# A change to a kernel

A Trainium2 kernel in raw Bass. Each change is traced through the code before it is run; then its result is given, and at the end why.

## The inputs

From the reference program:

~~~python
D_MODEL = 1024
BATCH = 1
SEQ = 256
DEPTH = 1
D_FF = 2816
PLE_DIM = 256
HG_HEADS = 4
HG_KDIM = 128
HG_VDIM = 128
HG_FDIM = HG_HEADS * HG_KDIM
HG_WIDTH = HG_HEADS * HG_VDIM
CHUNK = 64
MLA_HEADS = 4
Q_LORA = 256
KV_LORA = 128
NOPE_DIM = 128
ROPE_DIM = 64
V_DIM = 128
QK_DIM = NOPE_DIM + ROPE_DIM
MLA_WIDTH = MLA_HEADS * V_DIM
QBLOCK = 128
ROPE_THETA = 10000.0
MIX_WIDTH = HG_WIDTH + MLA_WIDTH
IN_SIZES = (HG_FDIM, HG_FDIM, HG_WIDTH, HG_WIDTH, Q_LORA, KV_LORA, ROPE_DIM)
IN_WIDTH = sum(IN_SIZES)
EPS = 1e-6
POOL_GROUPS = 4
POOL_WINDOWS = (2, 4, 8, 16)
POOL_GROUP_W = 128
POOL_W = POOL_GROUPS * POOL_GROUP_W
POOL_OUT_GROUP_W = D_MODEL // POOL_GROUPS
ATTN_HEADS = 16
HEAD_DIM = 64
ATTN_W = ATTN_HEADS * HEAD_DIM
Q_BLOCK = 128
N_BRANCH = 2
IN_W = POOL_W + 3 * ATTN_W + ATTN_HEADS + N_BRANCH * D_MODEL
PEER_HEADS = 8
N_KEYS = 128
N_EXPERTS = N_KEYS * N_KEYS
PEER_HALF = 128
PEER_KEY_DIM = 2 * PEER_HALF
PEER_TOPK = 16
TOK_CHUNK = 128
N_MOD = 6
def setup_inputs(seed=0):
    out = dict(first_inputs(seed))
    for name, value in second_inputs(seed + 1).items():
        if name != "x":
            out[name + "_2"] = value
    return out
def setup_inputs(seed=0):
    import zlib
    import numpy as np
    out = dict(_drawn_inputs(seed))
    spreads = {}
    factors = {'ln_ffn1': 4.16,
     'ln_mix': 2.889,
     'hg_out_norm': 4.942,
     'q_a_norm': 8.0,
     'kv_a_norm': 7.815,
     'ln_ffn2': 5.098,
     'ln_ple': 64.0,
     'norm1_g_2': 4.739,
     'pool_scale_2': 6.008,
     'norm2_g_2': 31.832,
     'final_g_2': 7.905}
    for name, (base, spread) in spreads.items():
        noise = np.random.default_rng([zlib.crc32(name.encode()), seed]).standard_normal(out[name].shape)
        drawn = base * np.exp(spread * noise) if base else spread * noise
        out[name] = __import__('jax').numpy.asarray(drawn.astype(out[name].dtype))
    for name, factor in factors.items():
        out[name] = (out[name] * factor).astype(out[name].dtype)
    return out
~~~

## The kernel

This version passes the check below. Parts that the changes do not touch are left out, as marked.

~~~python
from contextlib import ExitStack
import numpy as np
import concourse.bass as bass
from concourse import mybir
P = 128
T = 256
TB = T // P
D = 1024
C = D // P
FF = 2816
FC = FF // P
FB = FF // T
HH = 4
ROPE = 64
QK = 128 + ROPE
AH = 16
AD = 64
PH = 8
NK = 128
TK = 16
EPS = 1e-6
# ... lines 22 to 27 stand in the diff
RV = 8
UB = 4
UNITS = PH * TB
ARENA = 20400
AHEAD = 2
F32 = mybir.dt.float32
I32 = mybir.dt.int32
U32 = mybir.dt.uint32
ALU = mybir.AluOpType
# ... lines 37 to 44 stand in the diff
S_FFN2 = S_OUT + 4
S_DOWN2 = S_FFN2 + 2 * FB
S_PLE = S_DOWN2 + C
S_IN2 = S_PLE + 4
N_IN2 = 22
S_OUT2 = S_IN2 + N_IN2
S_PQ = S_OUT2 + 4
S_END = S_PQ + PH
def columns(widths):
    at, out = 0, {}
    for name, width in widths:
        out[name] = (at, at + width)
        at += width
    return out, at
VEC, N_VEC = columns([("ffn1", C), ("mix", C), ("ffn2", C), ("ple", C), ("final1", C), ("norm1", C),
                      ("norm2", C), ("pool_scale", C), ("hg_norm", HH), ("q_a", 2), ("kv_a", 1),
                      ("lb", 2 * HH), ("c", C), ("b_mod", 6 * C), ("b_f", 1)])
CON, N_CON = columns([("ident", P), ("swap", ROPE), ("causal", 2 * P), ("iota", TK), ("inv_freq", 1),
                      ("is_value", 1), ("not_value", 1), ("sel_q", AH), ("sel_k", AH)])
SMALL, N_SMALL = columns([("w_q_up", 2 * HH * QK), ("w_kv_up", HH * 2 * P), ("w_ple", 2 * D),
                          ("w_pool", 4 * T)])
class Chain:
    def __init__(self, eng, sem, apart):
        self.eng, self.sem, self.waited, self.n, self.turn = eng, sem, apart, 0, 0
# ... lines 69 to 74 left out
    def apart(self):
        self.eng.sem_inc(self.waited, 1)
    def loop(self, i, per):
        self.turn, self.start, self.per = i * per, self.n, per
    def end(self, turns):
        assert self.n - self.start == self.per, (self.n - self.start, self.per)
        self.n, self.turn = self.start + turns * self.per, 0
def program(nc, a, out):
    with ExitStack() as ctx:
        sems = {}
        def S(name):
            if name not in sems:
                sems[name] = ctx.enter_context(nc.semaphore(name))
            return sems[name]
        def sb(name, shape, dt=F32):
            return ctx.enter_context(nc.sbuf_tensor(name, shape, dt))
        ps = ctx.enter_context(nc.psum_tensor("ps", [P, 8, 512], F32))
        ring = sb("ring", [P, RING, SLOT22])
        vec = sb("vec", [P, N_VEC])
        con = sb("con", [P, N_CON])
        small = sb("small", [P, N_SMALL])
# ... lines 96 to 100 left out
        nrm = sb("nrm", [P, C, T])
        sq = sb("sq", [P, C, T])
        ones = sb("ones", [P, P])
# ... lines 104 to 108 left out
        mod = sb("mod", [P, 6 * C])
# ... lines 110 to 117 left out
        def carve(widths):
            at, views = 0, {}
            for name, width in widths:
                views[name] = arena[:, at:at + width]
                at += width
            assert at <= ARENA, at
            return views
        def heads(ap, n):
            return ap.rearrange("p (h t) -> p h t", h=n)
        def V(name, j=0, n=1):
            lo = VEC[name][0] + j
            return vec[:, lo:lo + n]
        def K(name, rows=P):
            lo, hi = CON[name]
            return con[0:rows, lo:hi]
        ident = K("ident")
        w_q_up = small[:, slice(*SMALL["w_q_up"])].rearrange("p (k n) -> p k n", k=2)
# ... lines 135 to 141 stand in the diff
                   ("qn", 1024), ("kn", 1024), ("va", 1024), ("pr", 1536), ("prT", 1536),
                   ("st", 64)])
        hq, hk, hqf = heads(m["q"], HH), heads(m["k"], HH), heads(m["qf"], HH)
        scT = m["sc"].rearrange("p (h b t) -> p h b t", h=HH, b=TB)
        sc7 = heads(m["sc7"], HH)
        hv = m["v"].rearrange("p (b n) -> p b n", b=TB)
        hg, ho = heads(m["g"], HH), heads(m["o"], HH)
        csq, osq, ostd = sq[:, 0:3, :], sq[:, 0:HH, :], sq[:, HH:C, :]
        cq, cqn = heads(m["cq"], 3), heads(m["cqn"], 3)
        xr, rot, rt = (heads(x, HH + 1) for x in (m["xr"], m["rot"], m["prT"][:, 0:(HH + 1) * T]))
        qn, kn = heads(m["qn"], HH), heads(m["kn"], HH)
        va = m["va"].rearrange("p (b n) -> p b n", b=TB)
        mixed = nrm
        s = carve([("qp", AH * T), ("kp", AH * T), ("v", TB * D), ("ga", C * T), ("gb", C * T),
                   ("pool", 4 * T), ("pr", 1536), ("prT", 1536), ("st", 64), ("f", 6 * T)])
        qp, kp = heads(s["qp"], AH), heads(s["kp"], AH)
        v2 = s["v"].rearrange("p (b n) -> p b n", b=TB)
        ga, gb, o2 = heads(s["ga"], C), heads(s["gb"], C), sq
        at = 0
        for name, groups in (("up", 4), ("s1", 4), ("s2", 3), ("s4", 2), ("s8", 1)):
            s[name] = small[:, at:at + groups * 272]
            at += groups * 272
        up, s1, s2, s4, s8 = (s[x].rearrange("p (g t) -> p g t", t=272) for x in ("up", "s1", "s2", "s4", "s8"))
        pooled = heads(s["pool"], 4)
        fl = heads(s["f"], 6)
        e = carve([("qT", 4 * T), ("U", RU * D), ("V", RV * D), ("junk", D), ("wk", 3 * 256), ("oh", 2 * 256), ("vals", UB * 64), ("sel", 32),
                   ("few", UB * 96)])
        qT = heads(e["qT"], 4)
        h2 = sq[:, :, :].rearrange("p c t -> p (c t)").rearrange("p (b n) -> p b n", b=TB)
        gtrow, fgrow = small[:, PH * 512:PH * 512 + D], lev_mask[:, :, :].rearrange("p l t -> p (l t)").bitcast(F32)
        gtb = inv_count[:, :, :].rearrange("p g t -> p (g t)").rearrange("p (c t) -> p c t", c=C)
        ubuf, vbuf = heads(e["U"], RU), heads(e["V"], RV)
        diag = nrm[:, :, :].rearrange("p c t -> p (c t)").rearrange("p (k t) -> p k t", k=TK)
        scores = small[:, 0:PH * 512].rearrange("p (h b n) -> p h b n", h=PH, b=TB)
        def pair(r):
            return ps[:, r, :].rearrange("p (t n) -> p t n", t=2)
        def slot8(r):
            return ring[:, r, 0:SLOT8].rearrange("p (k n) -> p k n", k=C)
        def slot22(r):
            return ring[:, r, :].rearrange("p (k n) -> p k n", k=FC)
        block = ctx.enter_context(nc.Block())
        @block.sync
        def _(sp):
            def load(src, at, slot, turn=0, free=True):
                r = slot % RING
# ... lines 187 to 194 stand in the diff
                    for j in range(RING):
                        load(src, i * RING + (at + j), slot + j, i * RING)
                for j in range(turns * RING, n):
# ... lines 198 to 206 stand in the diff
            stream(a["w22"], C, S_DOWN2, C)
            stream(a["w8"], at, S_PLE, S_END - S_PLE)
            for b in range(TB):
                sp.wait_ge(S("out_ready"), b + 1)
                sp.dma_start(out[b * P:(b + 1) * P, :], ubuf[:, b, :]).then_inc(S("stored"), 16)
            sp.wait_ge(S("stored"), 16 * TB)
        @block.tensor
        def _(pe):
            mm = nc.tensor.matmul
            def begin(slot, turn=0):
                pe.wait_ge(S(f"landed{slot % RING}"), turn * 4 + 16 * (slot // RING + 1))
                if slot >= RING:
                    pe.wait_ge(S("banks_freed"), turn + (slot - RING + 1))
            def features(slot, x, turn=0, n_at=None, tiles=((0, P), (P, P))):
                r = slot % RING
                begin(slot, turn)
                for t, (lo, width) in enumerate(tiles):
                    for k in range(C):
                        if n_at is not None and t == 0:
                            pe.wait_ge(S("normed"), n_at + k + 1)
                        last = mm(pair(r)[0:width, t, :], slot8(r)[:, k, lo:lo + width], x[:, k, :],
                                  start=(k == 0), stop=(k == C - 1))
                last.then_inc(S("slots_done"), 1)
            def tokens(slot, x):
                r = slot % RING
                begin(slot)
                for b in range(TB):
                    for k in range(C):
# ... lines 235 to 248 stand in the diff
                    pe.wait_ge(S("std_ready"), m)
# ... lines 250 to 256 stand in the diff
                    if j == 0:
                        pe.wait_ge(S("banks_freed"), slot)
                    for k in range(FC):
# ... lines 260 to 265 stand in the diff
                square_sum(m, C - 1)
            def residual(slot, x, m, extra=None):
                for j in range(4):
                    features(slot + j, x)
                    if extra:
                        extra(j)
# ... lines 272 to 285 left out
            def values(n, value, probs):
# ... lines 287 to 289 left out
                for b in range(TB):
                    for hd in range(4):
                        at = 512 + hd * T + b * P
                        last = nc.tensor.transpose(ps[:, 6 + b, hd * P:(hd + 1) * P], probs[:, at:at + P], ident)
                last.then_inc(S("probsT_ready"), 1)
                pe.wait_ge(S("probsT_copied"), n + 1)
                if n >= 1:
                    pe.wait_ge(S("attended_read"), n)
                for hd in range(4):
                    last = value(hd)
                last.then_inc(S("attended"), 1)
            pe.wait_ge(S("constants"), 2)
# ... lines 302 to 318 stand in the diff
                    pe.wait_ge(S("std_ready"), 2)
                else:
                    pe.wait_ge(S("level_read"), n)
                for hd in range(HH):
                    for b in range(TB):
                        at = slice(b * P, (b + 1) * P)
                        last = mm(ps[:, 4 + hd // 2, (hd % 2 * 2 + b) * P:(hd % 2 * 2 + b + 1) * P],
                                  k[:, hd, at], q[:, hd, at], start=True, stop=True)
# ... lines 327 to 331 left out
            def latent_sums():
                pe.wait_ge(S("latent_squared"), 2)
                to = latent(0)
                mm(to[:, 0, :], ones[:, :], csq[:, 0, :], start=True, stop=False)
                mm(to[:, 0, :], ones[:, :], csq[:, 1, :], start=False, stop=True)
                mm(to[:, 1, :], ones[:, :], csq[:, 2, :], start=True, stop=True).then_inc(S("latent_ready"), 1)
            def q_up(n):
                to = latent(n)
# ... lines 340 to 342 left out
                for j in range(2):
                    hd = (n - 1) % 2 * 2 + j
                    for k in range(2):
                        last = mm(to[0:width, j, :], w_q_up[:, k, hd * QK + off:hd * QK + off + width],
                                  cqn[:, k, :], start=(k == 0), stop=(k == 1))
                last.then_inc(S("latent_ready"), 1)
            def k_up(n):
                to = latent(n)
                if n == 5:
                    pe.wait_ge(S("latent_normed"), 2)
                for j in range(2):
                    last = mm(to[:, j, :], w_kv_up[:, (n - 5) * 2 + j, 0:P], cqn[:, 2, :], start=True, stop=True)
                last.then_inc(S("latent_ready"), 1)
            def v_up(n):
                to = latent(n)
                b = n - 7
                mm(to.rearrange("p t n -> p (t n)"), cqn[:, 2, b * P:(b + 1) * P], w_kv_up[:, :, P:2 * P],
                   start=True, stop=True).then_inc(S("latent_ready"), 1)
            def swapped(n):
                to = latent(n)
# ... lines 363 to 368 left out
                mm(to.rearrange("p t n -> p (t n)")[0:ROPE, 0:width], K("swap", ROPE),
                   xr[0:ROPE, j:j + width // T, :], start=True, stop=True).then_inc(S("latent_ready"), 1)
            features(S_IN, nrm, n_at=C)
            features(S_IN + 1, nrm)
            features(S_IN + 2, nrm)
            features(S_IN + 3, nrm)
            features(S_IN + 4, nrm)
            level(0, hq, hk)
            features(S_IN + 5, nrm, tiles=((0, P), (P, ROPE)))
            level(1, hqf, hk)
            tokens(S_IN + 6, nrm)
            latent_sums()
            level(2, hqf, hk)
            tokens(S_IN + 7, nrm)
# ... lines 383 to 405 left out
            for hd in range(HH):
                to = ps[:, 6 + hd // 2, (hd % 2) * T:(hd % 2 + 1) * T]
# ... lines 408 to 418 left out
            def mla_score(hd, b, to):
                at, upto = slice(b * P, (b + 1) * P), (b + 1) * P
                mm(to, qn[:, hd, at], kn[:, hd, 0:upto], start=True, stop=False)
                return mm(to, rot[0:ROPE, hd, at], rot[0:ROPE, HH, 0:upto], start=False, stop=True)
            def mla_value(hd):
                to = ps[:, 5 + hd // 2, (hd % 2) * T:(hd % 2 + 1) * T]
# ... lines 425 to 435 left out
            turns = (2 * FB) // RING
# ... lines 437 to 469 left out
            def fa_value(group):
                def value(hd):
                    head = 4 * group + hd
                    rows = slice((hd % 2) * AD, (hd % 2 + 1) * AD)
                    to = ps[rows, 4, (hd // 2) * T:(hd // 2 + 1) * T]
# ... lines 475 to 481 left out
            pe.wait_ge(S("banks_freed"), S_IN2 + 12)
# ... lines 483 to 544 left out
            def weigh(j, k, turn):
                acc = 4 + 2 * (j % TB)
                g = j * TK + k
                pe.wait_ge(S("diagonals"), turn * TK + (g + 1))
                pe.wait_ge(S(f"v_landed{g % RV}"), turn * (TK * 16 // RV) + 16 * (g // RV + 1))
                mm(ps[:, acc, :], diag[:, k, :], vbuf[:, g % RV, 0:512], start=False, stop=False,
                   skip_group_check=True)
                mm(ps[:, acc + 1, :], diag[:, k, :], vbuf[:, g % RV, 512:D], start=False, stop=False,
                   skip_group_check=True).then_inc(S("weighed"), 1)
            pe.wait_ge(S("banks_freed"), S_END)
# ... lines 555 to 559 left out
            with pe.Fori(0, UNITS // UB) as i:
                for j in range(UB):
                    for k in range(TK):
                        weigh(j, k, i * UB)
        @block.scalar
        def _(act):
# ... lines 566 to 568 left out
            act.dma_start(vec[:, :], a["vec"]).then_inc(S("vec_landed"), 16)
# ... lines 570 to 573 left out
            act.dma_start(small[:, :], a["small"]).then_inc(S("small_landed"), 16)
# ... lines 575 to 580 left out
            def square(m, c):
# ... lines 582 to 585 left out
                elif m in (1, 3):
                    act.wait_ge(S("banks_freed"), {1: S_DOWN1, 3: S_DOWN2}[m] + c + 1)
                else:
                    act.wait_ge(S("banks_freed"), {2: S_OUT, 4: S_PLE, 6: S_OUT2}[m] + c // 2 + 1)
# ... lines 590 to 592 left out
            def root(m):
                act.wait_ge(S("sum_ready"), m + 1)
                fn(std[:, 0, :], ps[:, 4, 0:T], ACT.Sqrt, bias=eps[:, 0:1], scale=1.0 / D).then_inc(S("std_ready"), 1)
            def shift(m, first):
                for c in range(C):
                    act.wait_ge(S("scaled"), (m - 5) * C + c + 1)
                    fn(nrm[:, c, :], nrm[:, c, :], ACT.Identity, bias=mod[:, first + c:first + c + 1]
# ... lines 600 to 605 left out
            act.wait_ge(S("angle"), 1)
            own(fn(sin[:, :], ang[:, 0, :], ACT.Sin))
            fn(cos[:, :], ang[:, 0, :], ACT.Sin, scale=0.5).then_inc(S("sines"), 1)
            root(0)
            def gate(slot, width, turn=0, first=False):
                act.wait_ge(S("slots_done"), turn + (slot + 1))
# ... lines 612 to 620 stand in the diff
            def copied(slot, *ins):
                ins[-1].then_inc(S("banks_freed"), 1)
            act.wait_ge(S("banks_freed"), S_IN)
            for j in range(2):
                act.wait_ge(S("slots_done"), S_IN + j + 1)
                fn(heads(m["b1"], HH)[:, 2 * j:2 * j + 2, :], pair((S_IN + j) % RING), ACT.Sigmoid)
                copied(S_IN + j, fn(hk[:, 2 * j:2 * j + 2, :], pair((S_IN + j) % RING), ACT.Sigmoid, scale=-1.0))
            for j in range(2):
                act.wait_ge(S("slots_done"), S_IN + j + 3)
                copied(S_IN + 2 + j, fn(hq[:, 2 * j:2 * j + 2, :], pair((S_IN + 2 + j) % RING), ACT.Copy))
            act.wait_ge(S("slots_done"), S_IN + 5)
            copied(S_IN + 4, fn(cq[:, 0:2, :], pair((S_IN + 4) % RING), ACT.Copy))
            act.wait_ge(S("banks_freed"), S_IN + 5)
            fn(csq[:, 0:2, :], cq[:, 0:2, :], ACT.Square).then_inc(S("latent_squared"), 1)
            act.wait_ge(S("slots_done"), S_IN + 6)
# ... lines 636 to 638 left out
            def values_out(j):
                act.wait_ge(S("slots_done"), S_IN + 7 + j)
                copied(S_IN + 6 + j, fn(hv[:, :, j * T:(j + 1) * T], pair((S_IN + 6 + j) % RING), ACT.Copy))
            def latent_out(n, to, rows=P):
                act.wait_ge(S("latent_ready"), n + 1)
                src = ps[0:rows, 6 + n % 2, :]
                fn(to, src if len(to.shape) == 2 else src.rearrange("p (t n) -> p t n", t=2), ACT.Copy
# ... lines 646 to 655 left out
            def out_gate(j):
                act.wait_ge(S("slots_done"), S_IN + 9 + j)
# ... lines 658 to 683 left out
            with act.Fori(0, FB // 2) as i:
                gate(S_FFN2, 2, i * 4)
                gate(S_FFN2 + 2, 2, i * 4)
            gate(S_FFN2 + 2 * (FB - 1), 2)
# ... lines 688 to 690 left out
            for j in range(4):
                act.wait_ge(S("slots_done"), S_PLE + j + 1)
                if j:
                    act.wait_ge(S("banks_freed"), S_PLE + j)
# ... lines 695 to 709 left out
            act.wait_ge(S("banks_freed"), S_IN2)
            for dst, base in ((qp, S_IN2), (kp, S_IN2 + 4)):
                for j in range(4):
                    act.wait_ge(S("slots_done"), base + j + 1)
                    src = pair((base + j) % RING)
                    fn(dst[0:AD, 4 * j:4 * j + 4:2, :], src[0:AD, :, :], ACT.Copy)
                    copied(base + j, fn(dst[AD:P, 4 * j + 1:4 * j + 4:2, :], src[AD:P, :, :], ACT.Copy))
            for j in range(4):
                act.wait_ge(S("slots_done"), S_IN2 + 8 + j + 1)
                copied(S_IN2 + 8 + j, fn(v2[:, :, j * T:(j + 1) * T], pair((S_IN2 + 8 + j) % RING), ACT.Copy))
            def in2_out(j):
                slot = S_IN2 + 12 + j
                act.wait_ge(S("slots_done"), slot + 1)
                if j < 2:
                    copied(slot, fn(up[:, 2 * j:2 * j + 2, 16:16 + T], pair(slot % RING), ACT.Copy))
                else:
                    to = ga if j < 6 else gb
                    c = (j - 2) % 4 * 2
                    copied(slot, fn(to[:, c:c + 2, :], pair(slot % RING), ACT.Sigmoid))
# ... lines 729 to 742 left out
            def turned_out(to):
                nonlocal turned
                act.wait_ge(S("turned"), turned + 1)
                fn(to, ps[:, 5 + turned % 2, :], ACT.Copy).then_inc(S("turned_copied"), 1)
                turned += 1
            for hd in range(PH):
                r = (S_PQ + hd) % RING
                act.wait_ge(S("slots_done"), S_PQ + hd + 1)
                if hd == 0:
                    act.wait_ge(S("banks_freed"), S_PQ)
# ... lines 753 to 761 left out
                fn(scores[:, hd, :, :].rearrange("p b n -> p (b n)"), ps[:, r, :], ACT.Copy
                   ).then_inc(S("banks_freed"), 1)
# ... lines 764 to 771 left out
                fn(weights(q)["expo"], top, ACT.Exp, bias=weights(q)["less"], accum_out=weights(q)["total"]
                   ).then_inc(S("gates_exp"), 1)
            def activate(j, turn=0):
                w = weights(j)
                act.wait_ge(S("dotted"), turn * TK + (j + 1) * TK)
                fn(w["act"], w["dots"], ACT.Gelu).then_inc(S("gelu_ready"), 1)
                act.wait_ge(S("weights"), turn + (j + 1))
                for k in range(TK):
                    g = j * TK + k
                    if isinstance(turn, int) and turn == 0 and g < TK:
                        pass
                    else:
                        act.wait_ge(S("weighed"), turn * TK + (g - TK + 1))
                    fn(diag[:, k, :], ident, ACT.Copy, scale=w["w"][:, k:k + 1]).then_inc(S("diagonals"), 1)
            for j in range(AHEAD):
                gate_exp(j)
            def expert_turn(turn, last):
                for j in range(UB):
                    activate(j, turn)
                    if not last or j + AHEAD < UB:
                        gate_exp(j + AHEAD, turn)
            expert_turn(0, False)
            with act.Fori(1, UNITS // UB - 1) as i:
                expert_turn(i * UB, False)
            expert_turn(UNITS - UB, True)
            for b in range(TB):
                act.wait_ge(S("summed"), b + 1)
                own(fn(ubuf[:, 2 + b, :], ubuf[:, b, :], ACT.Square, accum_out=lb[:, 4 + b, 0:1]))
                fn(lb[:, 6 + b, 0:1], lb[:, 4 + b, 0:1], ACT.Sqrt, bias=eps[:, 0:1], scale=1.0 / D
                   ).then_inc(S("last_std"), 1)
        @block.vector
        def _(dve):
# ... lines 804 to 812 left out
            def norm(m, gain, to, sem):
                inverse_std(m)
                for c in range(C):
                    v.scalar_tensor_tensor(to[:, c, :], h[:, c, :], gain[:, c:c + 1], rstd[:, 0, :], ALU.mult,
                                           ALU.mult).then_inc(S(sem), 1)
            dve.wait_ge(S("vec_landed"), 32)
            rows = V("lb", 0, 2 * HH).rearrange("p (r h) -> p r h", r=2)
# ... lines 820 to 825 left out
            own(v.tensor_scalar(ang[:, 2, :], ang[:, 1, :], ROUND, None, ALU.add))
            own(v.tensor_scalar(ang[:, 1, :], ang[:, 2, :], ROUND, None, ALU.subtract))
            for part in TURN:
                own(v.scalar_tensor_tensor(ang[:, 0, :], ang[:, 1, :], -part, ang[:, 0, :], ALU.mult, ALU.add))
            v.tensor_scalar(ang[:, 0, :], ang[:, 0, :], HALF_TURN, -HALF_TURN, ALU.min, ALU.max).then_inc(S("angle"), 1)
            norm(0, V("ffn1", 0, C), nrm, "normed")
            dve.wait_ge(S("sines"), 1)
            own(v.tensor_tensor(ang[:, 2, :], cos[:, :], cos[:, :], ALU.mult))
            own(v.tensor_scalar(cos[:, :], ang[:, 2, :], -2.0, 1.0, ALU.mult, ALU.add))
            dve.wait_ge(S("lb_exp"), 1)
            own(v.tensor_tensor(lb[:, 4, :], lb[:, 2, :], lb[:, 3, :], ALU.add))
            own(v.reciprocal(lb[:, 5, :], lb[:, 4, :]))
            own(v.tensor_tensor(lb[:, 0, :], lb[:, 2, :], lb[:, 5, :], ALU.mult))
            own(v.tensor_scalar(lb[:, 1, :], lb[:, 0, :], -1.0, 1.0, ALU.mult, ALU.add))
            def gated(slot, b, silus, turn=0):
                dve.wait_ge(S("slots_done"), turn + (slot + 2))
# ... lines 842 to 865 stand in the diff
                    v.scalar_tensor_tensor(h[:, j, :], ps[:, (slot + j) % RING, 0:T], 0.5, h[:, j, :], ALU.mult,
# ... lines 867 to 872 stand in the diff
                if hd % 2 == 0:
                    dve.wait_ge(S("banks_freed"), S_IN + hd // 2 + 1)
                one_less, low = lb[:, 1, hd:hd + 1], lb[:, 0, hd:hd + 1]
                v.tensor_scalar(f[:, hd, :], raw[:, hd, :], one_less, low, ALU.mult, ALU.add)
                own(v.tensor_scalar(hk[:, hd, :], hk[:, hd, :], one_less, None, ALU.mult))
            dve.wait_ge(S("banks_freed"), S_IN + 4)
# ... lines 879 to 887 left out
            def widen(n):
                z = 2 ** n
                src, dst = m[f"b{n % 2}"], m[f"b{(n + 1) % 2}"]
                blocks = HH * T // z
                whole = src[:, 0:blocks].rearrange("p (n two) -> p n two", two=2)
# ... lines 893 to 897 left out
                dve.sem_inc(S("level_operands"), 1)
# ... lines 899 to 901 left out
            def latent_inverse():
                dve.wait_ge(S("latent_copied"), 1)
                own(v.reciprocal(rstd[:, :, :].rearrange("p a t -> p (a t)"), std[:, :, :].rearrange("p a t -> p (a t)")))
                for k in range(2):
                    last = v.scalar_tensor_tensor(cqn[:, k, :], cq[:, k, :], V("q_a", k), rstd[:, 0, :], ALU.mult, ALU.mult)
                last.then_inc(S("latent_normed"), 1)
                v.scalar_tensor_tensor(cqn[:, 2, :], cq[:, 2, :], V("kv_a"), rstd[:, 1, :], ALU.mult, ALU.mult
                                       ).then_inc(S("latent_normed"), 1)
            latent_inverse()
            for n in range(2, LEVELS + 1):
# ... lines 912 to 916 left out
                if n >= 5:
# ... lines 918 to 923 left out
                    dve.sem_inc(S("rotated"), 1)
            dve.wait_ge(S("level_ready"), LEVELS + 2)
            v.tensor_copy(m["sc7"], ps[:, 4, :]).then_inc(S("scores_built"), 1)
            v.tensor_tensor(rot[0:ROPE, :, :], rot[0:ROPE, :, :], rt[0:ROPE, :, :], ALU.add).then_inc(S("rope_done"), 1)
            dve.wait_ge(S("hg_out"), 1)
            own(v.tensor_copy(m["o"], ps[:, 6:8, :].rearrange("p b n -> p (b n)")))
            dve.sem_inc(S("hg_copied"), 1)
            dve.wait_ge(S("hg_std"), 1)
            own(v.reciprocal(osq, ostd))
            for hd in range(HH):
                own(v.scalar_tensor_tensor(ho[:, hd, :], ho[:, hd, :], V("hg_norm", hd), osq[:, hd, :], ALU.mult, ALU.mult))
            v.tensor_tensor(mixed[:, 0:HH, :], ho[:, :, :], hg[:, :, :], ALU.mult).then_inc(S("hg_gated"), 1)
            causal = K("causal")
            def softmax(n, pr, st, scale):
# ... lines 938 to 950 left out
                dve.sem_inc(S("logits"), 1)
            def normalise(n, pr, st):
# ... lines 953 to 960 left out
                dve.sem_inc(S("probs_ready"), 1)
# ... lines 962 to 966 left out
            dve.wait_ge(S("banks_freed"), S_OUT)
            for j in range(4):
                dve.wait_ge(S("slots_done"), S_OUT + j + 1)
                v.tensor_tensor(h[:, 2 * j:2 * j + 2, :], pair((S_OUT + j) % RING), h[:, 2 * j:2 * j + 2, :], ALU.add
                                ).then_inc(S("banks_freed"), 1)
# ... lines 972 to 978 left out
            for j in range(4):
# ... lines 980 to 983 left out
                v.tensor_tensor(h[:, 2 * j:2 * j + 2, :], silu[:, :, :], h[:, 2 * j:2 * j + 2, :], ALU.add
                                ).then_inc(S("banks_freed"), 1)
                dve.sem_inc(S("ple_added"), 1)
# ... lines 987 to 1002 left out
            own(v.tensor_tensor_scan(fl[0:96, 4, :], fl[0:96, 3, :], fl[0:96, 0, :], 0.0, ALU.mult, ALU.add))
# ... lines 1004 to 1007 left out
            for row, odd in ((AD, 0), (0, 1)):
                rs = slice(row, row + 32)
                for dst, src, sel in ((qp, 0, "sel_q"), (kp, 1, "sel_k")):
                    v.tensor_tensor(dst[rs, odd:AH:2, :], over(fl[rs, src, :], AH // 2),
                                    cols(con[rs, CON[sel][0] + odd:CON[sel][1]:2], T), ALU.add
# ... lines 1013 to 1020 left out
            dve.wait_ge(S("banks_freed"), S_OUT2)
            for c in range(C):
# ... lines 1023 to 1025 left out
                ins = v.scalar_tensor_tensor(ga[:, c, :], ps[:, 5 + g % 2, t * T:(t + 1) * T], V("pool_scale", c),
# ... lines 1027 to 1032 left out
            v.tensor_tensor(gb[:, :, :], gb[:, :, :], ga[:, :, :], ALU.add).then_inc(S("branches"), 1)
            for j in range(4):
                dve.wait_ge(S("slots_done"), S_OUT2 + j + 1)
                for t in range(2):
                    c = 2 * j + t
                    ins = v.scalar_tensor_tensor(h[:, c, :], pair((S_OUT2 + j) % RING)[:, t, :],
                                                 mod[:, 2 * C + c:2 * C + c + 1], h[:, c, :], ALU.mult, ALU.add)
                ins.then_inc(S("banks_freed"), 1)
            modulated_norm(6, V("norm2", 0, C), 4 * C)
            v.tensor_tensor(gtb, cols(mod[:, 5 * C:6 * C], P),
                            ones[:, :].unsqueeze(1).to_broadcast([P, C, P]), ALU.mult).then_inc(S("gate_columns"), 1)
# ... lines 1044 to 1050 left out
            def choose(j, head, turn=0):
# ... lines 1052 to 1055 left out
                dve.wait_ge(S("banks_freed"), head + (S_PQ + 1))
                src = scores[:, head, b, :] if isinstance(head, int) else \
                    scores[:, bass.ds(head, 1), b, :].rearrange("p a n -> p (a n)")
                own(v.tensor_copy(work[:, 0:256], src), apart=True)
                for p in range(2):
                    top16(work[:, p * NK:(p + 1) * NK], vals[:, p * 16:(p + 1) * 16], index[:, p * 16:(p + 1) * 16],
                          work[:, 256:256 + NK])
                own(v.tensor_copy(work[:, 512:544], index))
                cand = work[:, 0:256]
                own(v.tensor_tensor(cand.rearrange("p (i j) -> p i j", i=TK), cols(vals[:, 0:TK], TK),
                                    over(vals[:, TK:2 * TK], TK), ALU.add), apart=True)
                top16(cand, vals[:, 32:48], index[:, 0:16], work[:, 256:512])
                if j >= AHEAD or not isinstance(turn, int):
                    pass
                own(v.tensor_scalar(few[:, 17:18], vals[:, 32:33], -1.0, None, ALU.mult))
                dve.sem_inc(S("chosen"), 1)
                own(v.tensor_scalar(index[:, 16:32], index[:, 0:16], TK - 1, None, ALU.bitwise_and))
                own(v.tensor_scalar(index[:, 0:16], index[:, 0:16], 4, None, ALU.logical_shift_right))
                own(v.tensor_copy(work[:, 544:576], index))
                hot = e["oh"].rearrange("p (k j) -> p k j", j=TK)
                own(v.tensor_tensor(hot, cols(work[:, 544:576], TK), over(iota, 2 * TK), ALU.is_equal))
                hot4 = e["oh"].rearrange("p (s k j) -> p s k j", s=2, j=TK)
                lists = work[:, 512:544].rearrange("p (s j) -> p s j", s=2).unsqueeze(2).to_broadcast([P, 2, TK, TK])
                own(v.tensor_tensor(hot4, hot4, lists, ALU.mult))
                own(v.tensor_reduce(work[:, 576:608], hot, AX, ALU.add))
                if j >= UB or not isinstance(turn, int):
                    dve.wait_ge(S("weighed"), turn * TK + (j - UB + 1) * TK)
                v.scalar_tensor_tensor(few[:, 80:96].bitcast(U32), work[:, 576:592], float(NK), work[:, 592:608],
                                       ALU.mult, ALU.add).then_inc(S("indices"), 1)
            def dots(j, turn=0):
                b = j % TB
                few = e["few"][:, j * 96:(j + 1) * 96]
                for k in range(TK):
                    g = j * TK + k
                    dve.wait_ge(S(f"u_landed{g % RU}"), turn * (TK * 16 // RU) + 16 * (g // RU + 1))
                    own(v.tensor_tensor_reduce(out=e["junk"], in0=ubuf[:, g % RU, :], in1=h2[:, b, :], scale=1.0,
                                               scalar=0.0, op0=ALU.mult, op1=ALU.add, accum_out=few[:, 32 + k:33 + k]))
                    dve.sem_inc(S("dotted"), 1)
# ... lines 1094 to 1101 left out
            for j in range(AHEAD):
                choose(j, j // TB)
            def expert_turn(i, last):
                turn = i * UB
                for j in range(UB):
                    dots(j, turn)
                    weigh(j, turn)
                    if not last or j + AHEAD < UB:
                        choose(j + AHEAD, i * (UB // TB) + (j + AHEAD) // TB, turn)
            turns = UNITS // UB
# ... lines 1112 to 1114 left out
            with dve.Fori(1, turns - 1) as i:
                own.loop(i - 1, per_turn)
                expert_turn(i, False)
            own.end(turns - 2)
            expert_turn(turns - 1, True)
# ... lines 1120 to 1122 left out
            for b in range(TB):
                dve.wait_ge(S("weighed"), UNITS * TK - (TB - 1 - b) * TK)
                own(v.tensor_tensor(e["junk"], ps[:, 4 + 2 * b:6 + 2 * b, :].rearrange("p a n -> p (a n)"), gtrow, ALU.mult))
                v.tensor_tensor(ubuf[:, b, :], e["junk"], ps[:, 2 * b:2 * b + 2, :].rearrange("p a n -> p (a n)"), ALU.add).then_inc(S("summed"), 1)
# ... lines 1127 to 1131 left out
        def _(pool):
# ... lines 1133 to 1136 left out
            g.memset(ones[:, :], 1.0).then_inc(S("constants"), 2)
            pool.wait_ge(S("slots_done"), S_IN)
            g.memset(m["sc"], 0.0).then_inc(S("scores_zeroed"), 1)
            pool.wait_ge(S("slots_done"), S_PLE)
# ... lines 1141 to 1145 left out
            pool.sem_inc(S("padded"), 1)
            pool.wait_ge(S("small_landed"), 16 * 5)
            pool.wait_ge(S("banks_freed"), S_IN2 + 14)
# ... lines 1149 to 1156 left out
            def fetch(j, turn, table, to, ring_size, landed, used):
# ... lines 1158 to 1160 left out
                for k in range(TK):
                    row = j * TK + k
                    if not (isinstance(turn, int) and turn * TK + row < ring_size):
                        pool.wait_ge(S(used), turn * TK + (row - ring_size + 1))
                        own.apart()
                    g.indirect_dma_start(to[:, row % ring_size, :], None, table,
                                         bass.IndirectOffsetOnAxis(ap=few[:, 80 + k:81 + k].bitcast(U32), axis=0)
                                         ).then_inc(S(f"{landed}{row % ring_size}"), 16)
# ... lines 1169 to 1179 left out
            with pool.Fori(1, UNITS // UB - 1) as i:
# ... lines 1181 to 1183 left out
TURN_INV = float(1.0 / (2.0 * np.pi))
HALF_TURN = 3.1415925
ROUND = float(1.5 * 2 ** 23)
def constants():
    con = np.zeros((P, N_CON), np.float32)
    def put(name, value, rows=P):
        con[:rows, CON[name][0]:CON[name][1]] = value
    put("ident", np.eye(P))
    swap = np.zeros((ROPE, ROPE))
# ... lines 1193 to 1197 left out
    tri = np.where(np.arange(P)[:, None] >= np.arange(P)[None, :], 0.0, NEG)
    put("causal", np.concatenate([np.zeros((P, P)), tri], 1))
    put("iota", np.arange(TK)[None, :])
    inv = (10000.0 ** (-np.arange(half, dtype=np.float64) / half)).astype(np.float32)
    put("inv_freq", np.concatenate([inv, inv])[:, None], ROPE)
    rows = np.arange(P) % 64
    put("is_value", (rows < AH)[:, None].astype(np.float32))
    put("not_value", ((rows >= AH) & (rows < 2 * AH))[:, None].astype(np.float32))
    put("sel_q", (rows[:, None] == AH + np.arange(AH)[None, :]).astype(np.float32))
    put("sel_k", (rows[:, None] == np.arange(AH)[None, :]).astype(np.float32))
    at = np.arange(P)
    masks = np.zeros((P, LEVELS + 1, P), np.int32)
    masks[:, 0] = np.eye(P)
    for n in range(LEVELS):
        sb, tb = at[:, None] >> n, at[None, :] >> n
        masks[:, n + 1] = (sb % 2 == 0) & (tb == sb + 1)
    inv_count = np.stack([1.0 / np.minimum(np.arange(T) + 1, 2 ** (g + 1)) for g in range(4)]).astype(np.float32)
    return con, masks, inv_count.reshape(1, 4 * T)
def kernel(**inputs):
    import concourse.bacc as bacc
    from concourse.bass_utils import run_bass_kernel_spmd
    x = {k: np.asarray(v) for k, v in inputs.items()}
    def slots(w, width=T):
        k, n = w.shape[0] // P, w.shape[1] // width
        return w.reshape(k, P, n, width).transpose(2, 1, 0, 3).reshape(n, P, k * width)
    def by_feature(w):
        return w.reshape(-1, P).T
    w_in, w_in2 = x["w_in"][0], x["w_in_2"][0]
    gate1, up1, mod = (slots(x[n][0]) for n in ("w1_gate", "w1_up", "w_mod_2"))
# ... lines 1227 to 1234 stand in the diff
    for b in range(FB):
        w8 += [gate2[b], up2[b]]
    w8 += list(slots(x["w_ple_gate"][0]))
    w8 += list(slots(np.concatenate([w_in2[:, 512:3584], w_in2[:, 0:512], w_in2[:, 3600:5648]], 1)))
    w8 += list(slots(x["w_out_2"][0]))
    w8 += list(slots(x["peer_w_query_2"][0]))
    w22 = np.concatenate([slots(x["w1_down"][0], P), slots(x["w2_down"][0], P)])
    con, masks, inv_count = constants()
    f_cols = w_in2[:, 3584:3600]
    wf = np.zeros((D, 96), np.float32)
    b_f = np.zeros((P, 1), np.float32)
    for at in (0, 16, 64, 80):
        wf[:, at:at + AH] = f_cols
        b_f[at:at + AH, 0] = x["b_f_2"][0]
    table = {"ffn1": "ln_ffn1", "mix": "ln_mix", "ffn2": "ln_ffn2", "ple": "ln_ple", "final1": "ln_final",
             "norm1": "norm1_g_2", "norm2": "norm2_g_2", "pool_scale": "pool_scale_2", "hg_norm": "hg_out_norm",
             "q_a": "q_a_norm", "kv_a": "kv_a_norm", "lb": "hg_lb_logits", "c": "c_2", "b_mod": "b_mod_2"}
    vec = np.concatenate([b_f if n == "b_f" else by_feature(x[table[n]]) for n in VEC], 1)
    small = np.concatenate([slots(x["w_q_up"][0], HH * QK)[0], x["w_kv_up"][0], slots(x["w_ple_proj"][0], D)[0],
                            x["w_pool_2"][0].transpose(1, 0, 2).reshape(P, 4 * T)], 1)
    arrays = {
        "x": slots(x["x"][0].T)[0].reshape(P, C, T),
# ... lines 1257 to 1263 stand in the diff
        "final_g": x["final_g_2"].reshape(1, D),
    }
    nc = bacc.Bacc("TRN2", target_bir_lowering=False, num_devices=1)
    feeds, aps = {}, {}
    for name, value in arrays.items():
        value = np.ascontiguousarray(value)
        feeds[f"in_{name}"] = value
        aps[name] = nc.dram_tensor(f"in_{name}", value.shape, mybir.dt.from_np(value.dtype), kind="ExternalInput").ap()
    out = nc.dram_tensor("out", (T, D), F32, kind="ExternalOutput").ap()
    program(nc, aps, out)
    result = run_bass_kernel_spmd(nc, [feeds], core_ids=[0])
    return result.results[0]["out"].reshape(1, T, D)
~~~

## The check

Each version is built for the chip and then run in the instruction-level simulator with its race detector on. The run must end, and the outputs must be finite and agree with the reference within bounds. A version can fail by a data race, a semaphore race, a deadlock, NaN or inf, wrong values, a read of memory that it has not written, or a refusal by the build. The simulator fills memory that was never written with NaN and refuses most reads of bytes that still belong to an earlier tile.

## Change 1, to the kernel above

~~~diff
--- before.py
+++ after.py
@@ -22,6 +22,8 @@
 SLOT8 = C * T
 SLOT22 = FC * P
 RING = 4
+MODS = 6 * D // T
+MOD_RING = 2
 NEG = -3.0e38
 LEVELS = 7
 RU = 8
@@ -37,8 +39,7 @@
 ACT = mybir.ActivationFunctionType
 AX = mybir.AxisListType.X
 S_FFN1 = 0
-S_MOD = S_FFN1 + 4 * FB
-S_DOWN1 = S_MOD + 2
+S_DOWN1 = S_FFN1 + 2 * FB
 S_IN = S_DOWN1 + C
 N_IN = 10
 S_OUT = S_IN + N_IN
@@ -135,7 +136,10 @@
         w_kv_up = small[:, slice(*SMALL["w_kv_up"])].rearrange("p (h n) -> p h n", h=HH)
         w_ple = small[:, slice(*SMALL["w_ple"])].rearrange("p (k n) -> p k n", k=2)
         w_pool = small[:, slice(*SMALL["w_pool"])].rearrange("p (g n) -> p g n", g=4)
-        gu = heads(carve([("gu", FC * T)])["gu"], FC)
+        ff = carve([("gu", FC * T), ("wm", MOD_RING * SLOT8), ("sum", RING * T)])
+        gu = heads(ff["gu"], FC)
+        wm = ff["wm"].rearrange("p (r k n) -> p r k n", r=MOD_RING, k=C)
+        mod_sum = heads(ff["sum"], RING)
         m = carve([("q", 1024), ("k", 1024), ("qf", 1024), ("sc", 1024), ("sc7", 512), ("b0", 1024),
                    ("b1", 1024), ("v", 1024), ("g", 1024), ("o", 1024), ("cq", 768), ("cqn", 768), ("xr", 1280),
                    ("rot", 1280),
@@ -187,8 +191,15 @@
                 if free:
                     sp.wait_ge(S("slots_done"), turn + (slot - RING + 1))
                 words = src.shape[2]
-                sp.dma_start(ring[:, r, 0:words], src[at, :, :] if isinstance(at, int) else
-                             src[bass.ds(at, 1), :, :].rearrange("a p n -> p (a n)")).then_inc(S(f"landed{r}"), 16)
+                sp.dma_start(ring[:, r, 0:words], row(src, at)).then_inc(S(f"landed{r}"), 16)
+            def row(src, at):
+                return src[at, :, :] if isinstance(at, int) else src[bass.ds(at, 1), :, :].rearrange("a p n -> p (a n)")
+            def load_mod(j, turn=0, free=True):
+                r = j % MOD_RING
+                if free:
+                    sp.wait_ge(S("mod_summed"), turn + (j - MOD_RING + 1))
+                sp.dma_start(wm[:, r, :, :].rearrange("p k n -> p (k n)"), row(a["wmod"], turn + j)
+                             ).then_inc(S(f"mod_landed{r}"), 16)
             def stream(src, at, slot, n):
                 turns = n // RING
                 with sp.Fori(0, turns) as i:
@@ -198,9 +209,24 @@
                     load(src, at + j, slot + j)
             for j in range(RING):
                 load(a["w8"], j, j, free=False)
-            stream(a["w8"], RING, RING, S_DOWN1 - RING)
+            for j in range(MOD_RING):
+                load_mod(j, free=False)
+            turns = (2 * FB - RING) // RING
+            with sp.Fori(0, turns) as i:
+                for j in range(RING):
+                    load(a["w8"], i * RING + (RING + j), RING + j, i * RING)
+                    load_mod(MOD_RING + j, i * RING)
+            mods = MOD_RING + turns * RING
+            for j in range((turns + 1) * RING, 2 * FB):
+                load(a["w8"], j, j)
+                load_mod(mods)
+                mods += 1
+            for j in range(C):
+                load(a["w22"], j, S_DOWN1 + j)
+                if mods < MODS:
+                    load_mod(mods)
+                    mods += 1
             at = S_DOWN1
-            stream(a["w22"], 0, S_DOWN1, C)
             n = S_DOWN2 - S_IN
             stream(a["w8"], at, S_IN, n)
             at += n
@@ -235,14 +261,13 @@
                         last = mm(pair(r)[:, b, :], x[:, k, b * P:(b + 1) * P], slot8(r)[:, k, :],
                                   start=(k == 0), stop=(k == C - 1))
                 last.then_inc(S("slots_done"), 1)
-            def modulation(slot, turn=0):
-                r = slot % RING
-                begin(slot, turn)
-                for t in range(2):
-                    for k in range(C):
-                        last = mm(ps[:, r, t:t + 1], slot8(r)[:, k, t * P:(t + 1) * P], V("c", k),
-                                  start=(k == 0), stop=(k == C - 1))
-                last.then_inc(S("slots_done"), 1)
+            def modulation(n, turn=0):
+                pe.wait_ge(S("mod_summed"), turn + (n + RING))
+                for j in range(2 * RING):
+                    to = ps[:, 5, 2 * n + j:2 * n + j + 1] if isinstance(turn, int) else \
+                        ps[:, 5, bass.ds(turn * 2 + (2 * n + j), 1)]
+                    last = mm(to, mod_sum[:, j // 2, (j % 2) * P:(j % 2 + 1) * P], ones[:, 0:1], start=True, stop=True)
+                last.then_inc(S("mod_read"), 1)
             def square_sum(m, c):
                 pe.wait_ge(S("squared"), m * C + c + 1)
                 if c == 0 and m:
@@ -250,7 +275,7 @@
                 last = mm(ps[:, 4, 0:T], ones[:, :], sq[:, c, :], start=(c == 0), stop=(c == C - 1))
                 if c == C - 1:
                     last.then_inc(S("sum_ready"), 1)
-            def down(slot, m):
+            def down(slot, m, mods=None):
                 for j in range(C):
                     r = (slot + j) % RING
                     begin(slot + j)
@@ -260,6 +285,8 @@
                         last = mm(ps[:, r, 0:T], slot22(r)[:, k, :], gu[:, k, :],
                                   start=(k == 0), stop=(k == FC - 1))
                     last.then_inc(S("slots_done"), 1)
+                    if mods is not None and j in (0, C - 1):
+                        modulation(mods + (RING if j else 0))
                     if j >= 2:
                         square_sum(m, j - 2)
                 square_sum(m, C - 2)
@@ -302,17 +329,17 @@
             pe.wait_ge(S("vec_landed"), 32)
             for c in range(C):
                 square_sum(0, c)
-            def ffn1_block(slot, turn=0, n_at=None):
-                features(slot, nrm, turn, n_at)
-                features(slot + 1, nrm, turn)
-                modulation(slot + 2, turn)
-                modulation(slot + 3, turn)
-            ffn1_block(0, n_at=0)
-            with pe.Fori(0, FB - 1) as i:
-                ffn1_block(4, i * 4)
-            modulation(S_MOD)
-            modulation(S_MOD + 1)
-            down(S_DOWN1, 1)
+            features(S_FFN1, nrm, n_at=0)
+            for j in range(1, RING):
+                features(j, nrm)
+            turns = (2 * FB - RING) // RING
+            with pe.Fori(0, turns) as i:
+                for j in range(RING):
+                    features(RING + j, nrm, i * RING)
+                modulation(0, i * RING)
+            for j in range((turns + 1) * RING, 2 * FB):
+                features(j, nrm)
+            down(S_DOWN1, 1, MODS - 2 * RING)
             def level(n, q, k):
                 pe.wait_ge(S("level_operands"), n + 1)
                 if n == 0:
@@ -612,9 +639,10 @@
                 if not first:
                     act.wait_ge(S("banks_freed"), turn + (slot - width + 2))
                 fn(silu[:, :, :], pair(slot % RING), ACT.Silu).then_inc(S("silu_ready"), 1)
-            gate(0, 4, first=True)
-            with act.Fori(0, FB - 1) as i:
-                gate(4, 4, i * 4)
+            gate(0, 2, first=True)
+            with act.Fori(0, FB // 2) as i:
+                gate(2, 2, i * 4)
+                gate(4, 2, i * 4)
             for c in range(C):
                 square(1, c)
             root(1)
@@ -842,24 +870,29 @@
                 dve.wait_ge(S("silu_ready"), silus)
                 v.tensor_tensor(gu[:, b, :] if isinstance(b, slice) else gu[:, bass.ds(b, 2), :], silu[:, :, :],
                                 pair((slot + 1) % RING), ALU.mult).then_inc(S("banks_freed"), 2)
-            def modulated(slot, col, turn=0):
-                dve.wait_ge(S("slots_done"), turn + (slot + 1))
-                lo = VEC["b_mod"][0]
-                if isinstance(col, int):
-                    v.tensor_tensor(mod[:, col:col + 2], ps[:, slot % RING, 0:2], vec[:, lo + col:lo + col + 2],
-                                    ALU.add).then_inc(S("banks_freed"), 1)
-                else:
-                    v.tensor_tensor(mod[:, bass.ds(col, 2)], ps[:, slot % RING, 0:2], vec[:, bass.ds(col + lo, 2)],
-                                    ALU.add).then_inc(S("banks_freed"), 1)
+            def weighted(j, turn=0, first=False):
+                r, to = j % MOD_RING, mod_sum[:, j % RING, :]
+                if j % RING == 0 and not first:
+                    dve.wait_ge(S("mod_read"), mod_turn + j // RING)
+                landed = 16 * (j // MOD_RING + 1)
+                dve.wait_ge(S(f"mod_landed{r}"), turn * (16 // MOD_RING) + landed)
+                own(v.tensor_scalar(to, wm[:, r, 0, :], V("c", 0), None, ALU.mult))
+                for k in range(1, C):
+                    own(v.scalar_tensor_tensor(to, wm[:, r, k, :], V("c", k), to, ALU.mult, ALU.add))
+                dve.sem_inc(S("mod_summed"), 1)
             gated(0, slice(0, 2), 1)
-            modulated(2, 0)
-            modulated(3, 2)
-            with dve.Fori(0, FB - 1) as i:
-                gated(4, i * 2 + 2, i + 2, i * 4)
-                modulated(6, i * 4 + 4, i * 4)
-                modulated(7, i * 4 + 6, i * 4)
-            modulated(S_MOD, 4 * FB)
-            modulated(S_MOD + 1, 4 * FB + 2)
+            for j in range(RING):
+                weighted(j, first=True)
+            with dve.Fori(0, FB // 2) as i:
+                mod_turn = i
+                own.loop(i, RING * C)
+                gated(2, i * 4 + 2, i * 2 + 2, i * 4)
+                weighted(RING, i * RING)
+                weighted(RING + 1, i * RING)
+                gated(4, i * 4 + 4, i * 2 + 3, i * 4)
+                weighted(RING + 2, i * RING)
+                weighted(RING + 3, i * RING)
+            own.end(FB // 2)
             def half_residual(slot):
                 for j in range(C):
                     dve.wait_ge(S("slots_done"), slot + j + 1)
@@ -867,6 +900,8 @@
                                            ALU.add).then_inc(S("banks_freed"), 1)
             half_residual(S_DOWN1)
             norm(1, V("mix", 0, C), nrm, "normed")
+            dve.wait_ge(S("mod_read"), MODS // RING)
+            own(v.tensor_tensor(mod[:, :], ps[:, 5, 0:2 * MODS], V("b_mod", 0, 2 * MODS), ALU.add))
             f = heads(m["b0"], HH)
             raw = heads(m["b1"], HH)
             for hd in range(HH):
@@ -1227,8 +1262,7 @@
     gate2, up2 = slots(x["w2_gate"][0]), slots(x["w2_up"][0])
     w8 = []
     for b in range(FB):
-        w8 += [gate1[b], up1[b], mod[2 * b], mod[2 * b + 1]]
-    w8 += [mod[2 * FB], mod[2 * FB + 1]]
+        w8 += [gate1[b], up1[b]]
     latent = np.concatenate([w_in[:, 2048:2496], np.zeros((D, 64), np.float32)], 1)
     w8 += list(slots(np.concatenate([w_in[:, 512:1024], w_in[:, 0:512], latent, w_in[:, 1024:2048]], 1)))
     w8 += list(slots(x["w_out"][0]))
@@ -1257,7 +1291,7 @@
         "p": slots(x["p"][0, 0].T)[0].reshape(P, 2, T),
         "pos": x["positions"].reshape(1, T).astype(np.int32),
         "vec": vec, "con": con, "lev_mask": masks, "inv_count": inv_count,
-        "w8": np.stack(w8), "w22": w22, "small": small,
+        "w8": np.stack(w8), "wmod": mod, "w22": w22, "small": small,
         "wf": slots(wf, 96)[0].reshape(P, C, 96),
         "keys": x["peer_sub_keys_2"][0].reshape(2 * PH, NK, P).transpose(2, 0, 1),
         "expert_u": x["peer_u_2"][0], "expert_v": x["peer_v_2"][0],
~~~

### Trace

**Step 1. The hunks, in order.**
- Constants: `MODS` = 6·1024/256 = 24 and `MOD_RING` = 2. The modulation slots leave the slot numbering: `S_DOWN1` = 22, `S_IN` = 30 (FB = 11).
- Arena: `ff` carves `gu`, `wm` (2 slots) and `mod_sum` (4 × T).
- Sync: `row`, `load_mod`, semaphores `mod_landed0/1` and `mod_summed`. The slot loads and mod loads are interleaved.
- Tensor: `modulation` becomes ones-column matmuls into PSUM bank 5, counted by `mod_read`. `down` takes `mods`. The FFN1 loop is rewritten.
- Scalar: FFN1 gates now have width 2.
- Vector: `weighted` replaces `modulated`, using `own`. `mod` is written once from bank 5 after `norm(1)`.
- Host: `w8` loses the mod slots, and `wmod` is a new input.

**Step 2. Space and layout.** `gu` 22·256 = 5632, `wm` 2·2048 = 4096, `sum` 1024: a total of 10752, under `ARENA` 20400. `wm` occupies columns 5632 to 9728 and `mod_sum` 9728 to 10752, which `m` later reuses as `b1`, `v`, `g`, `o`, `cq` and the head of `cqn`. The first such write is ScalarE's Sigmoid into `b1`, behind `act.wait_ge(S("banks_freed"), S_IN)`. Those 30 increments end in `half_residual`, which follows every `weighted` on VectorE, and that wait closes `b1`. `cq` lies over `mod_sum`; its write comes after `slots_done` S_IN+5, and TensorE issues those slots after `modulation(20)`.

**Step 3. Mod loads on the sync queue.** Two are primed. The loop has (22−4)//4 = 4 turns, loading mods 2 to 17. The tail j = 20, 21 loads 18 and 19. The w22 loop loads 20 to 23. That is 24 in all. `load_mod(2+j, i*4)` waits `mod_summed` ≥ 4i + j + 1, so the slot's previous mod has been summed. `row(a["wmod"], turn + j)` takes the matching row. On the consumer side, mod 4 waits `mod_landed0` ≥ 0·8 + 16·3 = 48, the third landing on slot 0 (mods 0, 2, 4). At i = 1, mod 8 waits 8·4 + 48 = 80, the fifth. One semaphore per slot is kept, as the Trainium skill's DMA page has it for in-flight slots, with the slot's previous consumer waited for before reload.

**Step 4. Matmul arithmetic.** `weighted` leaves Σₖ W[k·128+p, n]·c[k·128+p] on partition p. The matmul with `ones[:, 0:1]` sums over p and gives a [128, 1] column. For mod n the columns are 2n and 2n+1, which fits `by_feature` for `b_mod`. Every matmul is its own `start=True, stop=True` group, so the bit clearing over bank 5 (the Trainium skill's PSUM page) cannot disturb finished data. The final add takes one PSUM operand, 48 columns wide on both sides.

**Step 5. The `own` chain.** Each `weighted` issues 1 + 7 = 8 owned instructions, and four per turn make 32 = `RING * C`. `gated` has none. The assertion in `end` holds.

**Step 6. Gates.** ScalarE: `gate(0)`, then slots 2+4i and 4+4i for i = 0..4, reaching slot 20: eleven gates. Each after `gate(0)` waits `banks_freed` ≥ slot, so the previous pair has been consumed. VectorE: `gated(0)`, then pairs 2+4i and 4+4i with `silus` 2i+2 and 2i+3. The last is i = 4, slot 20, `gu` 20:22. The counts agree.

**Step 7. Can VectorE and TensorE block each other across `mod_read`?** The lines are `dve.wait_ge(S("mod_read"), mod_turn + j // RING)` in `weighted(RING)`, and `modulation(0, i * RING)` at the end of a TensorE turn.

First trip, i = 0. VectorE has done `gated(0)` and mods 0 to 3, then `gated(2)`: `banks_freed` = 4. `weighted(4)` waits `mod_read` ≥ 1. TensorE runs features 4 to 7, needing `banks_freed` up to 4, which is met. `modulation` needs `mod_summed` ≥ 4, also met. `mod_read` = 1 and both proceed.

Middle trip, i = 2. VectorE's `gated(10)` brings `banks_freed` to 12. `weighted` waits `mod_read` ≥ 3. TensorE's third turn runs features 12 to 15, needing up to 12, then `modulation` needing `mod_summed` ≥ 12. Both are met.

Trip i = 3. `gated(14)` gives 16; TensorE's fourth turn, features 16 to 19, needs up to 16. `mod_read` reaches 4. VectorE sums mods 16 and 17, runs `gated(16)` (`banks_freed` = 18), then sums 18 and 19 (`mod_summed` = 20).

**Step 8. Last trip, where the two loops have different lengths.** VectorE has `FB // 2` = 5 turns; TensorE has (22−4)//4 = 4. VectorE at i = 4:
- `gated(2, …, i * 4)` handles slots 18 and 19, giving `banks_freed` = 20.
- `weighted(RING, i * RING)` waits `mod_read` ≥ 4 + 1 = 5, because mod 20 overwrites `mod_sum` slot 0, holding mod 16.
- Only after that and `weighted(RING + 1)` comes `gated(4, …)` for slots 20 and 21, which would make `banks_freed` 22.

TensorE after its four turns: features 20 and 21 need `banks_freed` ≥ 17 and 18, both met. Then `down(S_DOWN1, 1, MODS - 2 * RING)` with j = 0: `begin(22)` needs `banks_freed` ≥ 19, met. Next stands

`if j == 0:` / `pe.wait_ge(S("banks_freed"), slot)`

with slot = 22. The fifth `mod_read` comes from `modulation(16)`, reached by `if mods is not None and j in (0, C - 1)` after the j = 0 matmuls, and so behind this wait.

**Step 9. Can another increment release either side?** `mod_read` is incremented only in `modulation`, on TensorE's own queue. `banks_freed` stands at ten pairs × 2 = 20. ScalarE's first `copied` sits behind `banks_freed` ≥ `S_IN` = 30, and `half_residual` comes later on VectorE. So 20 is final: TensorE waits for 22, VectorE waits for `mod_read` 5 with 4 reached. The cycle does not depend on timing.

**Step 10. Remaining places.** Sync would also stall, since mods 22 and 23 need `mod_summed` ≥ 21 and 22. That follows from the same cycle. Bank 5 is next written by `level(0, …)`, behind `level_operands`; the first increment's lines are left out, so nothing is claimed there. Execution does not get that far.

**Step 11. Weighing.** Loads, indices, sums and gate counts agree. The certain fault is the cycle at the fifth modulation group: VectorE holds the last `gated` behind `mod_read` 5, while TensorE holds the fifth `modulation` behind that `gated`. It is met on every schedule, before any output is written. The forecast is a deadlock.

Verdict before the run: it deadlocks (chance of passing: 3 in 100).

### Result

The version deadlocked.

~~~text
DeadlockException: Deadlock detected!
simulate(): machine quiescent with 41 timeline(s) still parked — deadlock:
  core 0 I-140: parked on SemWait { wait: SyncWait { sync_type: semaphore, id: 107, ant_name: Some("mod_summed"), wait_mode: sem_ge_imm, wait_value: Some(21), wait_reg: None }, receive_overhead_ns: 0 }
  core 0 I-3122: parked on SemWait { wait: SyncWait { sync_type: semaphore, id: 115, ant_name: Some("banks_freed"), wait_mode: sem_ge_imm, wait_value: Some(23), wait_reg: None }, receive_overhead_ns: 4 }
  core 0 I-596: parked on SemWait { wait: SyncWait { sync_type: semaphore, id: 115, ant_name: Some("banks_freed"), wait_mode: sem_ge_imm, wait_value: Some(22), wait_reg: None }, receive_overhead_ns: 29 }
[cut]
~~~

## Trying a fix

Step 8 found it. TensorE's `banks_freed` 22 in `down` is I-596; sync's `mod_summed` 21 and ScalarE's 23 follow; VectorE's `mod_read` 5 falls in the cut part. The fifth group must precede `down`'s wait; its operands, mods 16 to 19, need nothing behind that wait.

~~~diff
--- before.py
+++ after.py
@@ -286,6 +286,6 @@
                                   start=(k == 0), stop=(k == FC - 1))
                     last.then_inc(S("slots_done"), 1)
-                    if mods is not None and j in (0, C - 1):
-                        modulation(mods + (RING if j else 0))
+                    if mods is not None and j == C - 1:
+                        modulation(mods)
                     if j >= 2:
                         square_sum(m, j - 2)
@@ -340,5 +340,6 @@
             for j in range((turns + 1) * RING, 2 * FB):
                 features(j, nrm)
-            down(S_DOWN1, 1, MODS - 2 * RING)
+            modulation(MODS - 2 * RING)
+            down(S_DOWN1, 1, MODS - RING)
             def level(n, q, k):
                 pe.wait_ge(S("level_operands"), n + 1)
~~~

The moved group needs `mod_summed` 20, which VectorE reaches in trip 3 with `banks_freed` at 18. It gives `mod_read` 5, so the last `gated` brings `banks_freed` to 22 and `down` starts. The sixth group needs 24 sums, all made before `half_residual`; `mod_read` still ends at 6. Slot residues modulo 4 are unchanged. The risk is a second fault in code not yet reached, such as bank 5's reuse by `level`; a pass is likely. Chance of passing: 90 in 100.

The patched version passed the check.

The run confirms that moving the fifth group ahead of `down` removes the cycle, and that bank 5's handover, named as a risk, raised no objection in the simulator; the patched version was not run on a chip. The patch cures the fault and keeps the change whole. It adds no needless order: `down`'s first matmuls already needed the last `gated`, which itself follows the fifth `mod_read`.

## Why change 1 failed

The rule comes from the code: two in-order queues must not each stand at a wait whose increment the other issues only after its own wait. Before the change the same wait in `down`, there for 46, was harmless: modulation used ring slots, and VectorE's last `modulated` calls waited only for `slots_done` of slots that TensorE issues ahead of `down`. A chip would hang too; the Trainium skill's page on hangs lists unsatisfiable semaphore waits as a cause.

The trace in hindsight. Step 8 decided it, by stepping VectorE's fifth trip against TensorE's four. The printed message shows TensorE's side of the cycle; VectorE's wait for `mod_read` 5 is read from the code. Step 9 closed the escape by checking who else increments, and Step 10 foresaw that sync would stall too. Step 10 left the bank 5 handover to `level(0, ...)` open because of omitted lines; the failing run stopped earlier, and the patched version raised no objection there in the simulator.

To carry over. When a change makes two engines wait for each other's work, step both queues together and check that no increment one waits for stands behind a wait on work that it does only later. Where their loops differ in length, step the last trip of the longer loop too.
